# A change to a kernel

A Trainium2 kernel in raw Bass. Each change is traced through the code before it is run; then its result is given, and at the end why.

## The inputs

From the reference program:

~~~python
D_MODEL = 1024
BATCH = 1
SEQ = 256
DEPTH = 2
DEC_BATCH = 8
DEC_SEQ = 4
PAST_LEN = 2048
PAGE_SIZE = 128
MIX = D_MODEL
HEAD_DIM = 64
A_W = MIX // 4
B_W = (3 * MIX) // 8
C_W = MIX - A_W - B_W
A_DK = HEAD_DIM
A_DV = HEAD_DIM
A_HEADS = A_W // A_DV
B_BD = HEAD_DIM
B_BLOCKS = B_W // B_BD
C_DK = HEAD_DIM
C_DV = HEAD_DIM
C_HEADS = C_W // C_DV
LRU_C = 8.0
CONV_W = 4
CHUNK = 64
DN_CONV_CH = 2 * C_HEADS * C_DK + C_W
IN_SPLITS = (A_HEADS * A_DK, A_HEADS * A_DK, A_W, A_W, B_W, B_W,
             C_HEADS * C_DK, C_HEADS * C_DK, C_W, C_W, C_HEADS, C_HEADS)
N_IN = sum(IN_SPLITS)
PEER_HEADS = 8
PEER_DQ = 128
PEER_NKEYS = 128
PEER_TOPK = 16
PEER_N = PEER_NKEYS * PEER_NKEYS
PEER_BLOCK = 256
EPS = 1e-6
kernel_name = 'hymba_hgrn2_rglru_gdn_peer_step'
~~~

The reference program's inputs, by name, type and shape:

~~~text
x_prompt: float32 [1, 256, 1024]
x_sample: float32 [8, 4, 1024]
state_hgrn: float32 [2, 8, 4, 64, 64]
state_lru_h: float32 [2, 8, 384]
state_lru_conv: float32 [2, 8, 3, 384]
state_dn: float32 [2, 8, 6, 64, 64]
state_dn_conv: float32 [2, 8, 3, 1152]
c_prompt: float32 [1, 1024]
c_sample: float32 [8, 1024]
w_ada: float32 [2, 1024, 6144]
b_ada: float32 [2, 6144]
norm1_g: float32 [2, 1024]
norm2_g: float32 [2, 1024]
w_in: float32 [2, 1024, 3340]
lb_param: float32 [2, 256]
a_norm_g: float32 [2, 64]
lru_conv_w: float32 [2, 4, 384]
lru_conv_b: float32 [2, 384]
lru_wa: float32 [2, 6, 64, 64]
lru_ba: float32 [2, 384]
lru_wx: float32 [2, 6, 64, 64]
lru_bx: float32 [2, 384]
lru_L: float32 [2, 384]
dn_conv_w: float32 [2, 4, 1152]
dn_A_log: float32 [2, 6]
dn_dt_bias: float32 [2, 6]
dn_norm_g: float32 [2, 64]
w_out: float32 [2, 1024, 1024]
peer_wq: float32 [2, 1024, 1024]
peer_k1: float32 [2, 128, 64]
peer_k2: float32 [2, 128, 64]
peer_u: float32 [2, 16384, 1024]
peer_v: float32 [2, 16384, 1024]
final_norm_g: float32 [1024]
~~~

## The kernel

This version passes the check below. Parts that the changes do not touch are left out, as marked.

~~~python
from contextlib import ExitStack, contextmanager
import concourse.bass as bass
from concourse import mybir
F32 = mybir.dt.float32
BF16 = mybir.dt.bfloat16
F32R = mybir.dt.float32r
U32 = mybir.dt.uint32
ALU = mybir.AluOpType
ACT = mybir.ActivationFunctionType
AX = mybir.AxisListType.X
ds = bass.ds
P = 128
D = 1024
KD = D // P
DEPTH = 2
NP = 256
NB, NS = 8, 4
NT = NP + NB * NS
EPS = 1e-6
HD = 64
CONV = 4
A_PAIRS, B_TILES, C_PAIRS = 2, 3, 3
C_HEADS = 6
HEADS, NKEYS, TOPK = 8, 128, 16
RING = 3
PARTS = 3
IN_TILES = 26
SECTIONS = (3, 4, 2, 5, 0, 1)
# ... lines 29 to 32 left out
T_IN = 0
T_BETA = T_IN + IN_TILES
T_LOCAL0 = T_BETA + 1
T_GATE = T_LOCAL0 + LOCAL_T[0]
T_LOCAL1 = T_GATE + 1
T_HGRN = T_LOCAL1 + LOCAL_T[1]
T_OUT = T_HGRN + HGRN_T
T_QUERY = T_OUT + KD
# ... lines 41 to 46 stand in the diff
SIGM_Z = [2, 3]
GELU_Z = [11, 12, 13]
# ... lines 49 to 54 left out
SW = NP + NB * SS
SMALL = {}
_at = 0
# ... lines 58 to 64 stand in the diff
SMALL_W = _at
MIXC = {}
_at = 0
for _name, _n in (("block_ones", P), ("levels", 7 * P), ("tri", P), ("tri_s", 32), ("neg", P), ("neg_s", 32),
                  ("batch_cols", NB * 32), ("batch_rows", NB), ("block_rows", P // 8),
                  ("head_sum", 6 * 12), ("head_spread", 6 * P)):
# ... lines 71 to 77 stand in the diff
                  ("p_dc", 9 * 3), ("s_dc", 9 * NB * 3)):
    OUTS[_name] = (_at, _at + _n)
# ... lines 80 to 84 left out
    def __init__(self, eng, sem, base=0):
        self.eng, self.sem, self.base, self.n = eng, sem, base, 0
# ... lines 87 to 90 left out
class Steps:
    def __init__(self, eng, sem):
        self.eng, self.sem, self.n = eng, sem, 0
# ... lines 94 to 97 left out
    def wait(self, n):
        self.eng.wait_ge(self.sem, n)
# ... lines 100 to 102 left out
class Area:
    def __init__(self, tensor, at=0):
        self.tensor, self.at = tensor, at
    def take(self, *shape, dtype=None):
        n = 1
        for s in shape:
            n *= s
        ap = self.tensor[:, self.at:self.at + n]
        self.at += n
        assert self.at <= self.tensor.shape[1]
        if dtype is not None:
            ap = ap.bitcast(dtype)
        names = "abcd"[:len(shape)]
        if len(shape) > 1:
            ap = ap.rearrange(f"p ({' '.join(names)}) -> p {' '.join(names)}", **dict(zip(names, shape)))
        return ap
def spread(ap, axis, n):
    ap = ap.unsqueeze(axis)
    shape = list(ap.shape)
    shape[axis] = n
    return ap.broadcast_to(shape)
def batched(ap):
    return ap.rearrange("p k (b s) -> p k b s", b=NB)
@contextmanager
def signals(nc, names):
    with ExitStack() as ctx:
        sems = {n: ctx.enter_context(nc.semaphore(n)) for n in names.split()}
        yield sems
        for s in sems.values():
            nc.sync.sem_clear(s)
        nc.all_engine_barrier()
class Memory:
    def __init__(self, nc, ctx):
        def sb(name, shape, dtype=F32):
            return ctx.enter_context(nc.sbuf_tensor(name, shape, dtype))
# ... lines 138 to 140 left out
        self.keep = sb("keep", [P, KEEP_W])
        self.small = sb("small", [P, SMALL_W])
        self.mod = sb("mod", [P, 6 * KD, 1 + NB])
        self.gain = sb("gain", [P, 2, KD, 1 + NB])
# ... lines 145 to 158 stand in the diff
        self.mixc = a.take(MIXC_W)
        self.zact = a.take(14, NT)
        self.tok = a.take(3, 2 * C_HEADS)
# ... lines 162 to 168 left out
        self.after_local = a.at
        self.xb = a.take(B_TILES, XW)
# ... lines 171 to 178 stand in the diff
        self.best = t.take(2 * HEADS, TOPK)
        self.besti = t.take(2 * HEADS, TOPK, dtype=U32)
        self.bestf = t.take(2 * HEADS, TOPK)
        self.pos = t.take(HEADS * TOPK, dtype=U32)
# ... lines 183 to 188 stand in the diff
        return self.mixc[:, MIXC[name][0]:MIXC[name][1]]
    def out(self, name):
        return self.outs[:, OUTS[name][0]:OUTS[name][1]]
    def tile(self, n):
        return self.ring[:, n % RING, :].rearrange("p (k n) -> p k n", k=KD)
    def wait_tile(self, eng, n):
# ... lines 195 to 202 left out
def load_many(eng, m, stream, l, first, end):
    turns = (end - first) // RING
# ... lines 205 to 210 left out
def scale_shift(steps, m, which, ready):
# ... lines 212 to 214 left out
    at = product(0)
    for k in range(KD):
        hs = m.h[:, k, NP:NT].rearrange("p (b s) -> p b s", b=NB)
        steps.wait(at)
        gained = steps(v.tensor_tensor(hs, hs, spread(m.gain[:, which, k, 1:], 2, NS), ALU.mult))
        v.tensor_scalar(m.h[:, k, 0:NP], m.h[:, k, 0:NP], m.gain[:, which, k, 0:1], m.mod[:, shift + k, 0:1],
                        ALU.mult, ALU.add).then_inc(ready, 1)
        if k + 1 < KD:
            at = product(k + 1)
# ... lines 224 to 236 stand in the diff
    act.activation(m.square[:, k, :], m.x[:, k, :], ACT.Square).then_inc(ready, 1)
def sum_column(pe, m, k, out):
    return pe.matmul(out, m.ones, m.square[:, k, :], start=(k == 0), stop=(k == KD - 1))
def root_of_mean(act, m, sums):
    return act.activation(m.rms[:, :], sums, ACT.Sqrt, bias=m.eps, scale=1.0 / D)
# ... lines 242 to 250 left out
    eng.activation(m.parts[:, q % PARTS, 0, :], half_tile(m, t, half), ACT.Copy).then_inc(s["hi_ready"], 1)
def split_low(eng, m, s, first, g, j, half):
    t, q = first + j, 2 * j + half
    eng.wait_ge(s["hi_ready"], g * 2 * RING + (q + 1))
    eng.tensor_tensor(m.parts[:, q % PARTS, 1, :], half_tile(m, t, half), m.parts[:, q % PARTS, 0, :].bitcast(F32),
                      ALU.subtract).then_inc(m.done[t % RING] if half else s["lo_ready"], 1)
def wait_low(eng, m, s, first, g, j, half):
    t = first + j
    if half:
        eng.wait_ge(m.done[t % RING], g + (t // RING + 1))
    else:
# ... lines 262 to 274 stand in the diff
        for k in range(KD // 2):
            kk = half * KD // 2 + k
# ... lines 277 to 287 stand in the diff
def ada_product(pe, m, k, tile, ps):
    for j in range(4):
        mm = pe.matmul(ps[32 * j:32 * j + 32, 0:2 * P], m.cond[:, k, :], tile[:, 2 * P * j:2 * P * (j + 1)],
                       start=(k == 0), stop=(k == KD - 1))
# ... lines 292 to 294 left out
    for half in range(2):
        out = ps[:, 2 * P + 36 * half:2 * P + 36 * (half + 1)].rearrange("p (j c) -> p j c", j=4)
        mm = pe.matmul(out, rows[:, half * P:(half + 1) * P], corner, start=True, stop=True)
# ... lines 298 to 310 left out
def norm_gain(link, m, which, norm=None):
# ... lines 312 to 314 left out
def setup_block(nc, m, stream, x_in, c_in, keep_in):
    names = ("cond_loaded keep_loaded x_loaded cond_ready step squares_ready sums_ready root_ready rows_ready rows_out "
             "cols_ready cols_out")
    with signals(nc, names) as s, signals(nc, "ada_loaded0 ada_loaded1 ada_loaded2 ada_loaded3") as loaded, \
            nc.psum_tensor("ps_first", [P, 2, 512], F32) as ps, nc.psum_tensor("ps_sum", [P, 512], F32) as ps_sum, \
# ... lines 320 to 322 left out
        rows = Area(m.big, 2 * KD * D).take(2, 2 * P)
        first = KD * SECTIONS.index(0)
# ... lines 325 to 377 left out
def project_block(nc, m, l, hr, stream, small_in, mixc_in, state_in):
    names = ("small_loaded mixc_loaded states_loaded "
             "h_ready step z_out pads_ready hi_ready lo_ready parts_used h_hi h_lo")
    with signals(nc, names) as s, nc.psum_tensor("ps_z", [P, 4, 512], F32) as ps_z, \
            nc.psum_tensor("ps_tok", [P, 512], F32) as tok_ps, nc.Block() as block:
# ... lines 383 to 394 left out
            act.sem_inc(s["parts_used"], PARTS)
# ... lines 396 to 435 left out
        def _(v):
            steps = Steps(v, s["step"])
            def low(k):
                v.wait_ge(s["h_hi"], k + 1)
                v.tensor_tensor(hr[:, 1, k, :], m.h[:, k, :], hr[:, 0, k, :].bitcast(F32), ALU.subtract).then_inc(s["h_lo"], 1)
# ... lines 441 to 450 left out
        @block.tensor
        def _(pe):
# ... lines 453 to 459 stand in the diff
                for k in range(KD):
                    mm = pe.matmul(tok_ps[0:b - a, 12 * t:12 * t + 12], m.h[:, k, a:b], w[:, k, 0:12],
                                   start=(k == 0), stop=(k == KD - 1))
            mm.then_inc(m.done[T_BETA % RING], 1)
def local_block(nc, m, l, stream, ps_mod):
# ... lines 465 to 467 left out
    with signals(nc, names) as s, nc.psum_tensor("ps_q", [P, 6, 512], F32) as ps, nc.Block() as block:
# ... lines 469 to 487 left out
        rows = f.take(2 * P)
# ... lines 489 to 653 left out
def hgrn_block(nc, m, l, stream, ps_mod):
    C = 8
    BLOCKS = NP // C
# ... lines 657 to 661 left out
    with signals(nc, names) as s, nc.psum_tensor("ps_sums", [P, 3, 512], F32) as ps_sums, \
            nc.psum_tensor("ps_outer", [P, 4, 512], F32) as ps_outer, nc.Block() as block:
        f = Area(m.big, m.after_local)
        lb = f.take(A_PAIRS)
# ... lines 666 to 672 stand in the diff
        qt = f.take(A_PAIRS, NT)
# ... lines 674 to 681 left out
        after = f.take(A_PAIRS, BLOCKS, HD)
# ... lines 683 to 849 left out
            link(ve.tensor_scalar(lb, lb, m.par("lb_on"), None, ALU.mult))
# ... lines 851 to 919 left out
def delta_block(nc, m, l):
# ... lines 921 to 925 left out
    with signals(nc, names) as s, nc.psum_tensor("ps_1", [P, 1024], F32) as ps1, \
            nc.psum_tensor("ps_2", [P, 1024], F32) as ps2, nc.psum_tensor("ps_3", [P, 1024], F32) as ps3, \
            nc.psum_tensor("ps_4", [P, 1024], F32) as ps4, nc.Block() as block:
# ... lines 929 to 952 left out
        state = f.take(C_PAIRS, HD)
# ... lines 954 to 1208 left out
def output_block(nc, m, l, hr, stream, small_out, state_out):
# ... lines 1210 to 1213 left out
    HALF = KD // 2
    with signals(nc, names) as s, nc.psum_tensor("ps_w", [P, 8, 512], F32) as ps, nc.Block() as block:
        f = Area(m.big, m.free)
        sq = f.take(5, NT)
        tmp = f.take(KD, NB * NS)
# ... lines 1219 to 1228 left out
        def _(act):
# ... lines 1230 to 1232 left out
            act.activation(norm, ps[0:12, 4, 0:NT], ACT.Sqrt, bias=m.eps[0:12, :], scale=1.0 / HD).then_inc(s["root_ready"], 1)
            for k in range(KD):
                act.wait_ge(s["x_ready"], 2 * k + 2)
                square_column(act, m, k, s["squares2"])
            act.wait_ge(s["sums2"], 1)
# ... lines 1238 to 1244 stand in the diff
                    act.wait_ge(s["query_ready"], i + 1)
                else:
                    m.wait_done(act, T_QUERY + KD - 1)
                act.activation(m.query[:, h, :], ps[:, h, 0:NT], ACT.Copy).then_inc(s["query_out"], 1)
        @block.vector
        def _(v):
# ... lines 1251 to 1253 left out
            def gated(n):
                t = tiles[n]
                gate = m.zact[:, 6 + t, :] if t < 2 else m.zact[:, 11 + t - 5, :]
# ... lines 1257 to 1266 left out
            steps = Steps(v, s["step"])
# ... lines 1268 to 1273 left out
            v.wait_ge(s["x_ready"], 2 * KD)
            v.wait_ge(s["root2"], 1)
            inverse = steps(v.reciprocal(m.rms[:, :], m.rms[:, :]))
            steps.wait(inverse)
            for k in scale_shift(steps, m, 1, s["h_ready"]):
                pass
# ... lines 1280 to 1286 stand in the diff
            def half_product(half, first, end):
                for i in range(first, end):
# ... lines 1289 to 1328 left out
            for k in range(KD):
# ... lines 1330 to 1332 left out
                for i in range(HEADS):
                    h = (i + 1) % HEADS
                    mm = pe.matmul(ps[:, h, 0:NT], m.ring[:, t % RING, h * P:(h + 1) * P], m.h[:, k, :],
                                   start=(k == 0), stop=(k == KD - 1))
                    if k == KD - 1 and i < HEADS - 1:
# ... lines 1338 to 1348 stand in the diff
        def _(sp):
            load_many(sp, m, stream, l, T_U + RING, T_V + RING)
        @block.tensor
# ... lines 1352 to 1369 stand in the diff
            act.sem_inc(s["act_out"], RING)
# ... lines 1371 to 1381 stand in the diff
                gelu(g, j)
                split_high(act, m, s, T_U, g, j + 2, 1)
# ... lines 1384 to 1387 left out
            scores(1)
            tile(0, 0)
# ... lines 1390 to 1398 stand in the diff
        def _(pool):
# ... lines 1400 to 1421 stand in the diff
                link(v.tensor_tensor(c, spread(b[:, 0, :, :], 3, TOPK), spread(b[:, 1, :, :], 2, TOPK), ALU.add))
                score = m.sel[r, 2, tt, :].rearrange("p (h k) -> p h k", h=HEADS)
# ... lines 1424 to 1431 stand in the diff
                    link(v.tensor_copy(m.posf[r, :], m.posp[r, :]))
                    link(v.tensor_tensor(m.hit[r, :, :], spread(m.posf[r, :], 2, TOPK), spread(m.iota[r, 0:TOPK], 1, HEADS * TOPK),
                                         ALU.is_equal))
                    keys = m.bestf[r, side * HEADS:(side + 1) * HEADS, :]
# ... lines 1436 to 1461 stand in the diff
                act.activation(second[:, g, :, :], second[:, g, :, :], ACT.Square).then_inc(s["square_ready"], 1)
                act.wait_ge(s["square_ready"], q)
                act.activation(second[:, g, :, :], second[:, g, :, :], ACT.Relu, bias=m.ones[:, 0:1], scale=-1.0).then_inc(
# ... lines 1465 to 1469 left out
        def _(pe):
            pe.sem_inc(s["gate_ps"], SETS)
            for kind in range(3):
# ... lines 1473 to 1480 stand in the diff
                    pe.wait_ge(s["weighted"], i * SETS + (g + 1))
                    pe.wait_ge(s["second_ready"], i * SETS + (g + 1))
                    for c in range(GROUP):
                        if c % 2 == 0:
                            pe.wait_ge(s["first_ready"], i * (TURN // 2) + (g * GROUP // 2 + c // 2 + 1))
# ... lines 1486 to 1488 left out
        def _(pool):
            pool.wait_ge(s["turned_out"], 3)
            with pool.Fori(0, TURNS) as i:
                for g in range(SETS):
                    pool.wait_ge(s["gate_ps"], i * SETS + (g + 1))
                    pool.tensor_tensor(second[:, g, :, :], spread(m.iota, 1, GROUP),
                                       spread(selT[:, 1, ds(i * TURN + g * GROUP, GROUP)], 2, P),
                                       ALU.subtract).then_inc(s["distance_ready"], 1)
# ... lines 1497 to 1506 stand in the diff
                set_ = g % SETS
                v.wait_ge(s["gate_ps"], i * SETS + (g + 1))
# ... lines 1509 to 1517 left out
                v.tensor_tensor(a, a, ps_g[:, g, :, :].rearrange("p t e -> p e t"), ALU.mult).then_inc(s["weighted"], 1)
# ... lines 1519 to 1523 left out
            for g in range(SETS):
# ... lines 1525 to 1549 stand in the diff
                    hi, lo = part(m, 2 * j + half, 0), part(m, 2 * j + half, 1)
                    pe.wait_ge(s["hi_ready"], g * 2 * RING + (2 * j + half + 1))
                    for side in range(2):
# ... lines 1553 to 1571 stand in the diff
            act.sem_inc(s["parts_used"], PARTS)
            def tile(g, j):
                act.wait_ge(s["parts_used"], g * 2 * RING + (2 * j + PARTS - 2))
# ... lines 1575 to 1595 stand in the diff
            v.memset(zeros[:, :], 0.0).then_inc(s["zeroed"], 1)
# ... lines 1597 to 1607 stand in the diff
    with signals(nc, "y_ready saved") as s, nc.Block() as block:
# ... lines 1609 to 1614 left out
        def _(sp):
            for q in range(4):
                k = slice(2 * q, 2 * q + 2)
# ... lines 1618 to 1624 stand in the diff
        with nc.Fori(0, DEPTH) as l:
            with nc.sbuf_tensor("x_parts", [P, 2, KD, NT], F32R) as hr:
                project_block(nc, m, l, hr, stream, small_in, mixc_in, state_in)
            with nc.psum_tensor("ps_mod", [P, 512], F32) as ps_mod:
# ... lines 1629 to 1639 stand in the diff
        final_block(nc, m, y_out)
def host_layout(a):
# ... lines 1642 to 1646 left out
    stream = np.zeros((DEPTH, TILES, P, D), f)
    for n, section in enumerate(SECTIONS):
        rows = a["w_ada"].reshape(DEPTH, KD, P, 6, D)[:, :, :, section]
# ... lines 1650 to 1653 left out
    gate = stream[:, T_GATE].reshape(DEPTH, P, 8, P)
    for g, name in enumerate(("lru_wa", "lru_wx")):
        for t in range(B_TILES):
            for r in range(2):
                rows = slice(r * HD, (r + 1) * HD)
# ... lines 1659 to 1664 left out
    small = np.zeros((DEPTH, P, SMALL_W), f)
    def put(name, value):
        small[:, :, SMALL[name][0]:SMALL[name][1]] = value
# ... lines 1668 to 1672 left out
    first = np.concatenate([bias[0][:, :2 * KD], feat(a["norm1_g"])[0]], 1)
# ... lines 1674 to 1683 left out
    put("a_log", a["dn_A_log"][:, None, :])
    put("dt_bias", a["dn_dt_bias"][:, None, :])
# ... lines 1686 to 1691 stand in the diff
        put(name, a[key].reshape(DEPTH, NB, CONV - 1, n, P).transpose(0, 4, 3, 1, 2).reshape(DEPTH, P, -1))
    mixc = np.zeros((P, MIXC_W), f)
# ... lines 1694 to 1710 left out
    for n in range(6):
        for r in range(2):
# ... lines 1713 to 1725 stand in the diff
def host_outputs(r):
    import numpy as np
# ... lines 1728 to 1753 left out
~~~

## The check

Each version is built for the chip and then run in the instruction-level simulator with its race detector on. The run must end, and the outputs must be finite and agree with the reference within bounds. A version can fail by a data race, a semaphore race, a deadlock, NaN or inf, wrong values, a read of memory that it has not written, or a refusal by the build. The simulator fills memory that was never written with NaN and refuses most reads of bytes that still belong to an earlier tile. The race detector takes semaphore waits and drains, with what follows from them, as order. Queue order serves between TensorE's matmuls and transposes, except in the row-tile case below; on another engine it does not order a compute instruction's write after an earlier compute instruction's read, whatever the distance. It also counts as data races, when nothing orders them, two engines on one PSUM bank and 32-partition quadrant, reads included; two matmuls from different row tiles of one tiling mode into one bank and quadrant; and two Pool instructions in which different Q7 cores both read or both write the same 16 partitions, the cores being counted from each operand's start partition. A wait on an engine's compute instruction covers its earlier compute instructions. Most reads of SBUF or PSUM bytes last written under another tensor's name are refused, padding included.

## Change 1, to the kernel above

~~~diff
--- before.py
+++ after.py
@@ -41,6 +41,8 @@
 T_U = T_QUERY + KD
 T_V = T_U + NKEYS
 TILES = T_V + NKEYS
+TOPK_TILES = 90
+BIG = 36736
 OUT_K = (2, 3, 4, 0, 1, 5, 6, 7)
 SILU_Z = [0, 1, 6, 7, 23, 24, 25]
 PLAIN_Z = [4, 5, 8, 9, 10, 14, 15, 16, 17, 18, 19, 20, 21, 22]
@@ -58,7 +60,7 @@
 for _name, _n in (("norm1", KD), ("norm2", KD), ("b_ada", 6 * KD), ("lru_w", B_TILES * CONV), ("lru_b", B_TILES),
                   ("dn_w", 9 * CONV), ("ba", B_TILES), ("bx", B_TILES), ("lru_L", B_TILES), ("a_norm", 1),
                   ("dn_norm", 1), ("a_log", C_HEADS), ("dt_bias", C_HEADS), ("final", KD), ("lb", DEPTH * A_PAIRS),
-                  ("lb_on", 1), ("keys", NKEYS), ("lru_h", B_TILES * NB),
+                  ("lb_on", 1), ("keys", NKEYS), ("row_base", 2), ("lru_h", B_TILES * NB),
                   ("lru_conv", B_TILES * NB * (CONV - 1)), ("dn_conv", 9 * NB * (CONV - 1))):
     SMALL[_name] = (_at, _at + _n)
     _at += _n
@@ -71,7 +73,11 @@
     MIXC[_name] = (_at, _at + _n)
     _at += _n
 MIXC_W = _at
-KEEP_W = 3 * P + 1 + 3 * KD
+NSAMP = NB * NS
+FOLD = P // NSAMP
+SLOTS = HEADS * TOPK // FOLD
+KEEP_W = 3 * P + 1 + 3 * KD + NSAMP
+TOPK_GROUPS = ((0, P), (P, P), (NP, NSAMP))
 OUTS = {}
 _at = 0
 for _name, _n in (("p_h", B_TILES), ("s_h", B_TILES * NB), ("p_lc", B_TILES * 3), ("s_lc", B_TILES * NB * 3),
@@ -145,14 +151,15 @@
         self.cond = sb("cond", [P, KD, COND])
         self.rms = sb("rms", [P, NT])
         self.sel = sb("sel", [P, 3, 3, HEADS * TOPK])
-        self.big = sb("big", [P, NKEYS * NT])
-        self.act = self.big[:, :].rearrange("p (e t) -> p e t", t=NT)
+        self.big = sb("big", [P, BIG])
+        self.act = self.big[:, 0:NKEYS * NP].rearrange("p (e t) -> p e t", t=NP)
         self.ident = self.keep[:, 0:P]
         self.ones = self.keep[:, P:2 * P]
         self.iota = self.keep[:, 2 * P:3 * P]
         self.eps = self.keep[:, 3 * P:3 * P + 1]
         self.first_bias = self.keep[:, 3 * P + 1:3 * P + 1 + 2 * KD]
-        self.first_norm = self.keep[:, 3 * P + 1 + 2 * KD:KEEP_W]
+        self.first_norm = self.keep[:, 3 * P + 1 + 2 * KD:3 * P + 1 + 3 * KD]
+        self.folded = self.keep[:, 3 * P + 1 + 3 * KD:KEEP_W]
         self.loaded = [ctx.enter_context(nc.semaphore(f"tile_loaded{i}")) for i in range(RING)]
         self.done = [ctx.enter_context(nc.semaphore(f"tile_done{i}")) for i in range(RING)]
         a = Area(self.big)
@@ -171,8 +178,8 @@
         self.xc = a.take(9, XW)
         self.square = a.take(KD, NT)
         self.free = a.at
-        self.h = Area(self.big, NKEYS * NT - KD * NT).take(KD, NT)
-        t = Area(self.big, 80 * NT)
+        self.h = Area(self.big, BIG - KD * NT).take(KD, NT)
+        t = Area(self.big, TOPK_TILES * NP)
         self.query = t.take(HEADS, NT)
         self.score = t.take(3, 2 * HEADS, NKEYS)
         self.cand = t.take(HEADS, TOPK * TOPK)
@@ -183,6 +190,13 @@
         self.posp = t.take(HEADS * TOPK, dtype=U32)
         self.posf = t.take(HEADS * TOPK)
         self.hit = t.take(HEADS * TOPK, TOPK)
+        t = Area(self.big, NKEYS * NP)
+        self.rows = t.take(2, D)
+        self.tokens = t.take(D)
+        self.u_row = t.take(SLOTS, dtype=U32)
+        self.v_row = t.take(SLOTS, dtype=U32)
+        self.weight = t.take(SLOTS)
+        self.dot = t.take(SLOTS)
     def par(self, name):
         return self.small[:, SMALL[name][0]:SMALL[name][1]]
     def mix(self, name):
@@ -224,13 +238,15 @@
         steps.wait(gained)
         v.tensor_tensor(hs, hs, spread(m.mod[:, shift + k, 1:], 2, NS), ALU.add).then_inc(ready, 1)
         yield k
+def residual_prompt(v, m, which, k, psum, ready):
+    gate = (3 * which + 2) * KD + k
+    v.scalar_tensor_tensor(m.x[:, k, 0:NP], psum, m.mod[:, gate, 0:1], m.x[:, k, 0:NP], ALU.mult, ALU.add).then_inc(ready, 1)
 def residual(steps, m, which, k, psum, tmp, ready):
     v, gate = steps.eng, (3 * which + 2) * KD + k
     t = tmp[:, k, :].rearrange("p (b s) -> p b s", b=NB)
     gated = steps(v.tensor_tensor(t, psum[:, NP:NT].rearrange("p (b s) -> p b s", b=NB),
                                   spread(m.mod[:, gate, 1:], 2, NS), ALU.mult))
-    v.scalar_tensor_tensor(m.x[:, k, 0:NP], psum[:, 0:NP], m.mod[:, gate, 0:1], m.x[:, k, 0:NP],
-                           ALU.mult, ALU.add).then_inc(ready, 1)
+    residual_prompt(v, m, which, k, psum[:, 0:NP], ready)
     steps.wait(gated)
     v.tensor_tensor(m.x[:, k, NP:NT], m.x[:, k, NP:NT], tmp[:, k, :], ALU.add).then_inc(ready, 1)
 def square_column(act, m, k, ready):
@@ -262,13 +278,17 @@
         eng.wait_ge(s["lo_ready"], g * RING + (j + 1))
 def each_tile(eng, first, end, body):
     assert first % RING == 0
-    turns = end // RING
-    with eng.Fori(first // RING, turns) as g:
+    start, turns = first // RING, end // RING
+    if turns - start == 1:
         for j in range(RING):
-            body(g, j)
+            body(start, j)
+    elif turns > start:
+        with eng.Fori(start, turns) as g:
+            for j in range(RING):
+                body(g, j)
     for n in range(turns * RING, end):
         body(turns, n % RING)
-def split_product(pe, m, s, first, g, j, hr, out, columns=None):
+def split_product(pe, m, s, first, g, j, hr, out, tokens, columns=None):
     for half in range(2):
         hi, lo = part(m, 2 * j + half, 0), part(m, 2 * j + half, 1)
         pe.wait_ge(s["hi_ready"], g * 2 * RING + (2 * j + half + 1))
@@ -277,11 +297,11 @@
             if columns is not None:
                 pe.wait_ge(columns, kk + 1)
             for side in range(2):
-                pe.matmul(out, hi[:, k, :], hr[:, side, kk, :], start=(kk + side == 0), stop=False)
+                pe.matmul(out, hi[:, k, :], hr[:, side, kk, 0:tokens], start=(kk + side == 0), stop=False)
         wait_low(pe, m, s, first, g, j, half)
         for k in range(KD // 2):
             kk = half * KD // 2 + k
-            mm = pe.matmul(out, lo[:, k, :], hr[:, 0, kk, :], start=False, stop=(kk == KD - 1))
+            mm = pe.matmul(out, lo[:, k, :], hr[:, 0, kk, 0:tokens], start=False, stop=(kk == KD - 1))
         mm.then_inc(s["parts_used"], 1)
 def ada_index(i):
     return T_LOCAL0 + i if i < LOCAL_T[0] else T_LOCAL1 + i - LOCAL_T[0]
@@ -453,7 +473,7 @@
             for n in range(IN_TILES):
                 if n >= 4:
                     pe.wait_ge(s["z_out"], n - 3)
-                split_product(pe, m, s, T_IN, 0, n, hr, ps_z[:, n % 4, 0:NT], s["h_lo"] if n == 0 else None)
+                split_product(pe, m, s, T_IN, 0, n, hr, ps_z[:, n % 4, 0:NT], NT, s["h_lo"] if n == 0 else None)
             m.wait_tile(pe, T_BETA)
             w = m.tile(T_BETA)
             for t, (a, b) in enumerate(((0, 128), (128, 256), (256, 288))):
@@ -666,7 +686,7 @@
         omlb = f.take(A_PAIRS)
         gate = [None] + [f.take(A_PAIRS, NT) for _ in range(1, C)]
         key = f.take(A_PAIRS, NT)
-        q = f.take(A_PAIRS, NT)
+        q = m.zact[:, 9:11, :]
         start0 = f.take(A_PAIRS, NT)
         start1 = f.take(A_PAIRS, NT)
         since = f.take(A_PAIRS, NT)
@@ -1238,7 +1258,7 @@
             root_of_mean(act, m, ps[:, 0, 0:NT]).then_inc(s["root2"], 1)
             for k in range(KD):
                 act.wait_ge(s["h_ready"], 2 * k + 2)
-                act.activation(hr[:, 0, k, :], m.h[:, k, :], ACT.Copy).then_inc(s["h_hi"], 1)
+                act.activation(hr[:, 0, k, :], m.h[:, k, 0:NP], ACT.Copy).then_inc(s["h_hi"], 1)
             for i in range(HEADS):
                 h = (i + 1) % HEADS
                 if i < HEADS - 1:
@@ -1280,7 +1300,7 @@
             v.wait_ge(s["h_ready"], 2 * KD)
             for k in range(KD):
                 v.wait_ge(s["h_hi"], k + 1)
-                last = steps(v.tensor_tensor(hr[:, 1, k, :], m.h[:, k, :], hr[:, 0, k, :].bitcast(F32), ALU.subtract))
+                last = steps(v.tensor_tensor(hr[:, 1, k, :], m.h[:, k, 0:NP], hr[:, 0, k, :].bitcast(F32), ALU.subtract))
             steps.wait(last)
         @block.tensor
         def _(pe):
@@ -1338,11 +1358,8 @@
                         mm.then_inc(s["query_ready"], 1)
                 mm.then_inc(m.done[t % RING], 1)
 def experts_block(nc, m, l, hr, stream):
-    TT = 96
-    TURNS = NKEYS // RING
-    HALF = TURNS * 5 // 8
-    assert HALF * RING <= 80
-    names = "step score_ps score_out found act_out hi_ready lo_ready parts_used"
+    assert TOPK_TILES % RING == 0
+    names = "step score_ps score_out found act_out hi_ready lo_ready parts_used tokens_ps tokens_out folded"
     with signals(nc, names) as s, nc.psum_tensor("ps_s", [P, 2048], F32) as ps_s, \
             nc.psum_tensor("ps_u", [P, RING, 512], F32) as ps_u, nc.Block() as block:
         @block.sync
@@ -1352,18 +1369,24 @@
         def _(pe):
             def tile(g, j):
                 pe.wait_ge(s["act_out"], g * RING + (j + 1))
-                split_product(pe, m, s, T_U, g, j, hr, ps_u[:, j, 0:NT])
+                split_product(pe, m, s, T_U, g, j, hr, ps_u[:, j, 0:NP], NP)
             assert RING == 3
-            for tt in range(3):
+            for tt, (t0, n) in enumerate(TOPK_GROUPS):
                 if tt:
                     pe.wait_ge(s["score_out"], tt)
                 for h in range(HEADS):
                     for side in range(2):
                         r, c = side * 64, (side * HEADS + h) * NKEYS
-                        mm = pe.matmul(ps_s[0:TT, c:c + NKEYS], m.query[r:r + 64, h, tt * TT:(tt + 1) * TT],
+                        mm = pe.matmul(ps_s[0:n, c:c + NKEYS], m.query[r:r + 64, h, t0:t0 + n],
                                        m.par("keys")[r:r + 64, :], start=True, stop=True)
                 mm.then_inc(s["score_ps"], 1)
                 tile(0, tt)
+            pe.wait_ge(s["score_out"], 3)
+            for k in range(KD):
+                for q in range(FOLD):
+                    mm = pe.matmul(ps_s[q * NSAMP:(q + 1) * NSAMP, k * P:(k + 1) * P], m.h[:, k, NP:NT], m.ident,
+                                   start=True, stop=True)
+            mm.then_inc(s["tokens_ps"], 1)
             each_tile(pe, RING, NKEYS, tile)
         @block.scalar
         def _(act):
@@ -1371,11 +1394,12 @@
             act.sem_inc(s["parts_used"], PARTS)
             def scores(tt):
                 act.wait_ge(s["score_ps"], tt + 1)
-                act.activation(m.score[0:TT, tt, :, :].rearrange("p a b -> p (a b)"), ps_s[0:TT, :], ACT.Copy).then_inc(
+                n = TOPK_GROUPS[tt][1]
+                act.activation(m.score[0:n, tt, :, :].rearrange("p a b -> p (a b)"), ps_s[0:n, :], ACT.Copy).then_inc(
                     s["score_out"], 1)
             def gelu(g, j):
                 act.wait_ge(s["parts_used"], g * 2 * RING + (2 * (j + 1) + PARTS))
-                act.activation(m.act[:, ds(g * RING + j, 1), :].squeeze(1), ps_u[:, j, 0:NT],
+                act.activation(m.act[:, ds(g * RING + j, 1), :].squeeze(1), ps_u[:, j, 0:NP],
                                ACT.Gelu_apprx_tanh).then_inc(s["act_out"], 1)
             def tile(g, j):
                 split_high(act, m, s, T_U, g, j + 2, 0)
@@ -1390,9 +1414,11 @@
             scores(2)
             tile(0, 1)
             tile(0, 2)
-            each_tile(act, RING, HALF * RING, tile)
+            each_tile(act, RING, TOPK_TILES, tile)
             act.wait_ge(s["found"], 3)
-            each_tile(act, HALF * RING, NKEYS - 2, tile)
+            act.wait_ge(s["tokens_ps"], 1)
+            act.activation(m.tokens, ps_s[:, 0:D], ACT.Copy).then_inc(s["tokens_out"], 1)
+            each_tile(act, TOPK_TILES, NKEYS - 2, tile)
             for n in (NKEYS - 2, NKEYS - 1):
                 gelu(n // RING, n % RING)
         @block.gpsimd
@@ -1400,22 +1426,24 @@
             def tile(g, j):
                 for half in range(2):
                     split_low(pool, m, s, T_U, g, j, half)
-            each_tile(pool, 0, NKEYS, tile)
+            def first_half(g, j):
+                split_low(pool, m, s, T_U, g, j, 0)
+            each_tile(pool, 0, TOPK_TILES, tile)
+            each_tile(pool, TOPK_TILES, NKEYS, first_half)
         @block.vector
         def _(v):
             link = Chain(v, s["step"])
-            sides = m.score[0:TT, :, :, :]
-            r = slice(0, TT)
             def top16(values, best, index):
                 link(v.max(best[:, 0:8], values))
                 v.max_index(index[:, 0:8], best[:, 0:8], values)
                 link(v.match_replace(values, best[:, 0:8], values, -3.4e38))
                 link(v.max(best[:, 8:16], values))
                 link(v.max_index(index[:, 8:16], best[:, 8:16], values))
-            for tt in range(3):
+            for tt, (_, rows) in enumerate(TOPK_GROUPS):
+                r = slice(0, rows)
                 v.wait_ge(s["score_out"], tt + 1)
                 for n in range(2 * HEADS):
-                    top16(sides[:, tt, n, :], m.best[r, n, :], m.besti[r, n, :])
+                    top16(m.score[r, tt, n, :], m.best[r, n, :], m.besti[r, n, :])
                 link(v.tensor_copy(m.bestf[r, :, :], m.besti[r, :, :]))
                 b = m.best[r, :, :].rearrange("p (s h) k -> p s h k", s=2)
                 c = m.cand[r, :, :].rearrange("p h (a b) -> p h a b", a=TOPK)
@@ -1424,8 +1452,9 @@
                 pos = m.pos[r, :].rearrange("p (h k) -> p h k", h=HEADS)
                 for h in range(HEADS):
                     top16(m.cand[r, h, :], score[:, h, :], pos[:, h, :])
+                v.wait_ge(s["tokens_ps"], 1)
                 link(v.tensor_tensor(m.posf[r, :].rearrange("p (h k) -> p h k", h=HEADS), score,
-                                     score[:, :, 0:1].broadcast_to([TT, HEADS, TOPK]), ALU.subtract))
+                                     score[:, :, 0:1].broadcast_to([rows, HEADS, TOPK]), ALU.subtract))
                 link(v.tensor_copy(m.sel[r, 2, tt, :], m.posf[r, :]))
                 for side, op, arg in ((0, ALU.logical_shift_right, 4), (1, ALU.bitwise_and, 15)):
                     link(v.tensor_single_scalar(m.posp[r, :], m.pos[r, :], arg, op))
@@ -1436,26 +1465,44 @@
                     hit = m.hit[r, :, :].rearrange("p (h k) a -> p h k a", h=HEADS)
                     link(v.tensor_tensor(hit, hit, spread(keys, 2, TOPK), ALU.mult))
                     link(v.tensor_reduce(m.sel[r, side, tt, :], m.hit[r, :, :], AX, ALU.add))
-                v.sem_inc(s["found"], 1)
+                if tt < 2:
+                    v.sem_inc(s["found"], 1)
+            r = slice(0, NSAMP)
+            first, second = m.sel[r, 0, 2, :], m.sel[r, 1, 2, :]
+            base = m.par("row_base")
+            link(v.scalar_tensor_tensor(m.posf[r, :], first, float(NKEYS), second, ALU.mult, ALU.add))
+            link(v.tensor_scalar(m.posf[r, :], m.posf[r, :], base[r, 0:1], None, ALU.add))
+            for q in range(FOLD):
+                v.tensor_copy(m.u_row[q * NSAMP:(q + 1) * NSAMP, :], m.posf[r, q * SLOTS:(q + 1) * SLOTS]).then_inc(s["folded"], 1)
+            v.wait_ge(s["folded"], FOLD)
+            link(v.scalar_tensor_tensor(m.posf[r, :], second, float(NKEYS), first, ALU.mult, ALU.add))
+            link(v.tensor_scalar(m.posf[r, :], m.posf[r, :], base[r, 1:2], None, ALU.add))
+            for q in range(FOLD):
+                v.tensor_copy(m.v_row[q * NSAMP:(q + 1) * NSAMP, :], m.posf[r, q * SLOTS:(q + 1) * SLOTS]).then_inc(s["folded"], 1)
+            v.wait_ge(s["folded"], 2 * FOLD)
+            v.sem_inc(s["found"], 1)
+            def second_half(g, j):
+                v.wait_ge(s["lo_ready"], g * RING + (j + 1))
+                split_low(v, m, s, T_U, g, j, 1)
+            each_tile(v, TOPK_TILES, NKEYS, second_half)
 def gates_block(nc, m, l):
-    TT = 96
     GROUP = 4
-    TURN = 12
+    TURN = 16
     SETS = TURN // GROUP
-    TURNS = NT // TURN
-    names = "step exp_ready gates_ready turned turned_out first_ready distance_ready square_ready second_ready gate_ps weighted"
-    with signals(nc, names) as s, nc.sbuf_tensor("selT", [P, 3, NT], F32) as selT, \
-            nc.sbuf_tensor("onehot", [P, 2, SETS, GROUP, P], F32) as onehot, nc.psum_tensor("ps_t", [P, 2, 512], F32) as ps_t, \
+    TURNS = NP // TURN
+    names = "step folded exp_ready gates_ready turned turned_out first_ready distance_ready square_ready second_ready gate_ps weighted"
+    with signals(nc, names) as s, nc.sbuf_tensor("selT", [P, 3, NP], F32) as selT, \
+            nc.sbuf_tensor("onehot", [P, SETS, GROUP, P], F32) as second, nc.psum_tensor("ps_t", [P, 2, 512], F32) as ps_t, \
             nc.psum_tensor("ps_g", [P, SETS, GROUP, P], F32) as ps_g, nc.Block() as block:
-        e = m.sel[0:TT, 2, :, :].rearrange("p t (h k) -> p t h k", h=HEADS)
-        total = m.rms[0:TT, 0:3 * HEADS].rearrange("p (t h) -> p t h", h=HEADS)
-        first, second = onehot[:, 0, :, :, :], onehot[:, 1, :, :, :]
+        kinds = ((slice(0, P), slice(0, 2)), (slice(0, NSAMP), slice(2, 3)))
+        first = m.rows.rearrange("p a b -> p (a b)").rearrange("p (s g e) -> p s g e", s=SETS, g=GROUP)
         @block.scalar
         def _(act):
-            act.activation(m.sel[0:TT, 2, :, :], m.sel[0:TT, 2, :, :], ACT.Exp).then_inc(s["exp_ready"], 1)
+            for r, t in kinds:
+                act.activation(m.sel[r, 2, t, :], m.sel[r, 2, t, :], ACT.Exp).then_inc(s["exp_ready"], 1)
             for kind in range(3):
                 act.wait_ge(s["turned"], kind + 1)
-                act.activation(selT[:, kind, :], ps_t[:, kind % 2, 0:NT], ACT.Copy).then_inc(s["turned_out"], 1)
+                act.activation(selT[:, kind, :], ps_t[:, kind % 2, 0:NP], ACT.Copy).then_inc(s["turned_out"], 1)
             def group(i, g):
                 q = i * SETS + (g + 1)
                 act.wait_ge(s["distance_ready"], q)
@@ -1473,8 +1520,8 @@
                 if kind == 2:
                     pe.wait_ge(s["turned_out"], 1)
                     pe.wait_ge(s["gates_ready"], 1)
-                for tt in range(3):
-                    mm = pe.transpose(ps_t[:, kind % 2, tt * TT:(tt + 1) * TT], m.sel[0:TT, kind, tt, :], m.ident[0:TT, 0:TT])
+                for tt in range(2):
+                    mm = pe.transpose(ps_t[:, kind % 2, tt * P:(tt + 1) * P], m.sel[:, kind, tt, :], m.ident)
                 mm.then_inc(s["turned"], 1)
             with pe.Fori(0, TURNS) as i:
                 for g in range(SETS):
@@ -1497,10 +1544,18 @@
         @block.vector
         def _(v):
             link = Chain(v, s["step"])
-            v.wait_ge(s["exp_ready"], 1)
-            link(v.tensor_reduce(total, e, AX, ALU.add))
-            link(v.reciprocal(total, total))
-            v.tensor_tensor(e, e, spread(total, 3, TOPK), ALU.mult).then_inc(s["gates_ready"], 1)
+            for n, (r, t) in enumerate(kinds):
+                e = m.sel[r, 2, t, :].rearrange("p t (h k) -> p t h k", h=HEADS)
+                total = m.rms[r, HEADS * t.start:HEADS * t.stop].rearrange("p (t h) -> p t h", h=HEADS)
+                v.wait_ge(s["exp_ready"], n + 1)
+                link(v.tensor_reduce(total, e, AX, ALU.add))
+                link(v.reciprocal(total, total))
+                v.tensor_tensor(e, e, spread(total, 3, TOPK), ALU.mult).then_inc(s["gates_ready"], 1)
+            v.wait_ge(s["gates_ready"], 2)
+            for q in range(FOLD):
+                v.tensor_copy(m.weight[q * NSAMP:(q + 1) * NSAMP, :],
+                              m.sel[0:NSAMP, 2, 2, q * SLOTS:(q + 1) * SLOTS]).then_inc(s["folded"], 1)
+            v.wait_ge(s["folded"], FOLD)
             v.wait_ge(s["turned_out"], 3)
             v.sem_inc(s["weighted"], SETS)
             def onehots(i, g):
@@ -1525,25 +1580,32 @@
                 if g + 1 < SETS:
                     onehots(TURNS - 1, g + 1)
                 weigh(TURNS - 1, g)
-def combine_block(nc, m, l, stream):
+def combine_block(nc, m, l, stream, u_rows):
     AHEAD = 3
     assert RING % AHEAD == 0 and PARTS == 3
+    TURNS = NKEYS // RING
+    HALF = SLOTS // 2
+    DOT, ADD = 1, 2 + HALF
+    assert ADD + HALF <= TURNS - 3
     names = ("step zeroed summed hi_ready lo_ready parts_used act_hi act_lo x_ready squares_ready sums_ready root_loaded "
-             "root_ready")
-    with signals(nc, names) as s, nc.psum_tensor("ps_y", [P, 8, 512], F32) as ps, \
-            nc.sbuf_tensor("act_parts", [P, AHEAD, 2, NT], F32R) as act_parts, \
-            nc.sbuf_tensor("zeros", [P, NT], BF16) as zeros, \
-            nc.sbuf_tensor("gated", [P, KD, NB * NS], F32) as tmp, nc.Block() as block:
+             "root_ready fetched0 fetched1 row_used0 row_used1 dots_ready act_ready weighted samples_ready samples_summed")
+    with signals(nc, names) as s, nc.psum_tensor("ps_y", [P, KD, NP], F32) as ps, \
+            nc.psum_tensor("ps_n", [P, 512], F32) as ps_n, nc.psum_tensor("ps_m", [P, 512], F32) as ps_m, \
+            nc.sbuf_tensor("act_parts", [P, AHEAD, 2, NP], F32R) as act_parts, \
+            nc.sbuf_tensor("zeros", [P, 512], BF16) as zeros, \
+            nc.sbuf_tensor("gated", [P, KD, NSAMP], F32) as tmp, nc.Block() as block:
         def column(g, j):
             return m.act[:, ds(g * RING + j, 1), :].squeeze(1)
+        def pair(k):
+            return ps[:, 2 * k:2 * k + 2, :]
         @block.sync
         def _(sp):
             load_many(sp, m, stream, l, T_V + RING, TILES)
         @block.tensor
         def _(pe):
             pe.wait_ge(s["zeroed"], 1)
-            for k in range(KD):
-                pe.matmul(ps[:, k, 0:NT], zeros[:, 0:P], zeros[:, :], start=True, stop=False)
+            for k in range(KD // 2):
+                pe.matmul(pair(k), zeros[:, 0:P], zeros[:, :], start=True, stop=False)
             def tile(g, j):
                 pe.wait_ge(s["act_hi"], g * RING + (j + 1))
                 for half in range(2):
@@ -1553,19 +1615,25 @@
                         if side and half == 0:
                             pe.wait_ge(s["act_lo"], g * RING + (j + 1))
                         for k in range(KD // 2):
-                            pe.matmul(ps[:, half * KD // 2 + k, 0:NT], hi[:, k, :], act_parts[:, j % AHEAD, side, :],
+                            pe.matmul(ps[:, half * KD // 2 + k, :], hi[:, k, :], act_parts[:, j % AHEAD, side, :],
                                       start=False, stop=False)
                     wait_low(pe, m, s, T_V, g, j, half)
                     for k in range(KD // 2):
-                        mm = pe.matmul(ps[:, half * KD // 2 + k, 0:NT], lo[:, k, :], act_parts[:, j % AHEAD, 0, :],
+                        mm = pe.matmul(ps[:, half * KD // 2 + k, :], lo[:, k, :], act_parts[:, j % AHEAD, 0, :],
                                        start=False, stop=False)
                     mm.then_inc(s["parts_used"], 1)
-            each_tile(pe, 0, NKEYS, tile)
+            each_tile(pe, 0, RING * (TURNS - 2), tile)
+            pe.wait_ge(s["samples_ready"], 1)
             for k in range(KD):
-                pe.matmul(ps[:, k, 0:NT], zeros[:, 0:P], zeros[:, :], start=False, stop=True).then_inc(s["summed"], 1)
+                mm = pe.matmul(ps_m[:, NSAMP * k:NSAMP * (k + 1)], m.tokens[:, k * P:(k + 1) * P], m.folded,
+                               start=True, stop=True)
+            mm.then_inc(s["samples_summed"], 1)
+            each_tile(pe, RING * (TURNS - 2), NKEYS, tile)
+            for k in range(KD // 2):
+                pe.matmul(pair(k), zeros[:, 0:P], zeros[:, :], start=False, stop=True).then_inc(s["summed"], 1)
             for k in range(KD):
                 pe.wait_ge(s["squares_ready"], k + 1)
-                mm = sum_column(pe, m, k, ps[:, 0, 0:NT])
+                mm = sum_column(pe, m, k, ps_n[:, 0:NT])
             mm.then_inc(s["sums_ready"], 1)
         @block.scalar
         def _(act):
@@ -1575,21 +1643,40 @@
                 act.activation(act_parts[:, j % AHEAD, 0, :], column(g, j), ACT.Copy).then_inc(s["act_hi"], 1)
                 for half in range(2):
                     split_high(act, m, s, T_V, g, j, half)
-            each_tile(act, 0, NKEYS, tile)
+            each_tile(act, 0, RING * (DOT + HALF), tile)
+            act.wait_ge(s["dots_ready"], 1)
+            act.activation(m.dot, m.dot, ACT.Gelu_apprx_tanh).then_inc(s["act_ready"], 1)
+            each_tile(act, RING * (DOT + HALF), NKEYS, tile)
             act.activation(m.rms[:, 0:1], m.eps, ACT.Sqrt).then_inc(s["root_loaded"], 1)
             act.wait_ge(s["root_loaded"], 1)
             for k in range(KD):
-                act.wait_ge(s["x_ready"], 2 * k + 2)
+                act.wait_ge(s["x_ready"], k + 2)
                 square_column(act, m, k, s["squares_ready"])
             act.wait_ge(s["sums_ready"], 1)
-            root_of_mean(act, m, ps[:, 0, 0:NT]).then_inc(s["root_ready"], 1)
+            root_of_mean(act, m, ps_n[:, 0:NT]).then_inc(s["root_ready"], 1)
         @block.gpsimd
         def _(pool):
             def tile(g, j):
                 pool.wait_ge(s["act_hi"], g * RING + (j + 1))
                 pool.tensor_tensor(act_parts[:, j % AHEAD, 1, :], column(g, j), act_parts[:, j % AHEAD, 0, :].bitcast(F32),
                                    ALU.subtract).then_inc(s["act_lo"], 1)
-            each_tile(pool, 0, NKEYS, tile)
+            def fetch(table, index, slot):
+                used = slot // 2 if table is u_rows else HALF + slot // 2
+                if used:
+                    pool.wait_ge(s[f"row_used{slot % 2}"], used)
+                pool.indirect_dma_start(m.rows[:, slot % 2, :], None, table,
+                                        bass.IndirectOffsetOnAxis(ap=index[:, slot % SLOTS:slot % SLOTS + 1], axis=0)).then_inc(
+                    s[f"fetched{slot % 2}"], 16)
+            v_rows = stream.rearrange("l t p d -> (l t p) d")
+            for turn in range(TURNS):
+                for j in range(RING):
+                    tile(turn, j)
+                    for table, index, at in ((u_rows, m.u_row, DOT), (v_rows, m.v_row, ADD)):
+                        if j == 0 and 0 <= turn - at < HALF:
+                            fetch(table, index, 2 * (turn - at) + 1)
+                        if j == 2 and 0 <= turn + 1 - at < HALF:
+                            fetch(table, index, 2 * (turn + 1 - at))
+            each_tile(pool, RING * TURNS, NKEYS, tile)
         @block.vector
         def _(v):
             steps = Steps(v, s["step"])
@@ -1597,11 +1684,48 @@
             def tile(g, j):
                 for half in range(2):
                     split_low(v, m, s, T_V, g, j, half)
-            each_tile(v, 0, NKEYS, tile)
+            def tile_dot(g, j):
+                tile(g, j)
+                if j:
+                    q = j - 1
+                    v.wait_ge(s[f"fetched{q}"], (g - (DOT - 1)) * 16)
+                    v.scalar_tensor_tensor(m.rows[:, q, :], m.rows[:, q, :], 1.0, m.tokens, ALU.mult, ALU.mult,
+                                           accum_out=m.dot[:, ds((g - DOT) * 2 + q, 1)]).then_inc(s[f"row_used{q}"], 1)
+            def tile_add(g, j):
+                tile(g, j)
+                if j:
+                    q = j - 1
+                    v.wait_ge(s[f"fetched{q}"], (g - (ADD - HALF - 1)) * 16)
+                    if q:
+                        v.wait_ge(s["row_used0"], g - (ADD - HALF - 1))
+                    else:
+                        v.wait_ge(s["row_used1"], g - (ADD - HALF))
+                    v.scalar_tensor_tensor(m.tokens, m.rows[:, q, :], m.dot[:, ds((g - ADD) * 2 + q, 1)], m.tokens,
+                                           ALU.mult, ALU.add).then_inc(s[f"row_used{q}"], 1)
+            each_tile(v, 0, RING * DOT, tile)
+            each_tile(v, RING * DOT, RING * (DOT + HALF), tile_dot)
+            for q in range(2):
+                v.wait_ge(s[f"row_used{q}"], HALF)
+            v.sem_inc(s["dots_ready"], 1)
+            v.memset(m.tokens, 0.0).then_inc(s["weighted"], 1)
+            each_tile(v, RING * (DOT + HALF), RING * (DOT + HALF) + RING, tile)
+            v.wait_ge(s["act_ready"], 1)
+            v.tensor_tensor(m.dot, m.dot, m.weight, ALU.mult).then_inc(s["weighted"], 1)
+            v.wait_ge(s["weighted"], 2)
+            each_tile(v, RING * ADD, RING * (ADD + HALF), tile_add)
+            v.wait_ge(s["row_used1"], 2 * HALF)
+            v.sem_inc(s["samples_ready"], 1)
+            each_tile(v, RING * (ADD + HALF), RING * (TURNS - 1), tile)
+            v.wait_ge(s["samples_summed"], 1)
+            gate = 5 * KD
+            gated = steps(v.tensor_tensor(batched(tmp), batched(ps_m[:, 0:KD * NSAMP].rearrange("p (k t) -> p k t", k=KD)),
+                                          spread(m.mod[:, gate:gate + KD, 1:], 3, NS), ALU.mult))
+            steps.wait(gated)
+            v.tensor_tensor(m.x[:, :, NP:NT], m.x[:, :, NP:NT], tmp[:, :, :], ALU.add).then_inc(s["x_ready"], 1)
+            each_tile(v, RING * (TURNS - 1), NKEYS, tile)
             for k in range(KD):
-                v.wait_ge(s["summed"], k + 1)
-                residual(steps, m, 1, k, ps[:, k, :], tmp, s["x_ready"])
-            v.wait_ge(s["x_ready"], 2 * KD)
+                v.wait_ge(s["summed"], k // 2 + 1)
+                residual_prompt(v, m, 1, k, ps[:, k, :], s["x_ready"])
             v.wait_ge(s["root_ready"], 1)
             steps.wait(steps(v.reciprocal(m.rms[:, :], m.rms[:, :])))
 def final_block(nc, m, y_out):
@@ -1618,7 +1742,7 @@
                 sp.wait_ge(s["y_ready"], 2 * q + 2)
                 sp.dma_start(y_out[:, k, :], m.h[:, k, :]).then_inc(s["saved"], 16)
             sp.wait_ge(s["saved"], 64)
-def build(nc, stream, small_in, mixc_in, keep_in, state_in, x_in, c_in, y_out, small_out, state_out):
+def build(nc, stream, u_rows, small_in, mixc_in, keep_in, state_in, x_in, c_in, y_out, small_out, state_out):
     with ExitStack() as ctx:
         m = Memory(nc, ctx)
         setup_block(nc, m, stream, x_in, c_in, keep_in)
@@ -1629,11 +1753,11 @@
                 local_block(nc, m, l, stream, ps_mod)
                 hgrn_block(nc, m, l, stream, ps_mod)
             delta_block(nc, m, l)
-            with nc.sbuf_tensor("h_parts", [P, 2, KD, NT], F32R) as hr:
+            with nc.sbuf_tensor("h_parts", [P, 2, KD, NP], F32R) as hr:
                 output_block(nc, m, l, hr, stream, small_out, state_out)
                 experts_block(nc, m, l, hr, stream)
             gates_block(nc, m, l)
-            combine_block(nc, m, l, stream)
+            combine_block(nc, m, l, stream, u_rows)
             for sem in m.loaded + m.done:
                 nc.sync.sem_clear(sem)
             nc.all_engine_barrier()
@@ -1686,6 +1810,8 @@
     put("final", a["final_norm_g"].reshape(KD, P).T[None])
     put("lb", np.concatenate([a["lb_param"][n].reshape(A_PAIRS, P).T for n in range(DEPTH)], 1)[None])
     put("lb_on", (np.arange(DEPTH) > 0).astype(f)[:, None, None])
+    layer = np.arange(DEPTH)
+    put("row_base", np.stack([layer * NKEYS * NKEYS, (layer * TILES + T_V) * P], 1)[:, None, :])
     put("keys", np.concatenate([a["peer_k1"], a["peer_k2"]], 2).transpose(0, 2, 1))
     put("lru_h", a["state_lru_h"].reshape(DEPTH, NB, B_TILES, P).transpose(0, 3, 2, 1).reshape(DEPTH, P, -1))
     for name, key, n in (("lru_conv", "state_lru_conv", B_TILES), ("dn_conv", "state_dn_conv", 9)):
@@ -1713,13 +1839,14 @@
             heads_of[r * HD:(r + 1) * HD, n, 2 * n + r] = 1
     const("head_sum", heads_of.reshape(P, -1))
     const("head_spread", heads_of.transpose(2, 1, 0).reshape(12, -1))
-    keep = np.concatenate([np.eye(P), np.ones((P, P)), np.tile(np.arange(P), (P, 1)), np.full((P, 1), EPS), first], 1).astype(f)
+    keep = np.concatenate([np.eye(P), np.ones((P, P)), np.tile(np.arange(P), (P, 1)), np.full((P, 1), EPS), first,
+                           np.tile(np.eye(NSAMP), (FOLD, 1))], 1).astype(f)
     def heads(v, n):
         return v.reshape(DEPTH, NB, n, 2, HD, HD).transpose(0, 3, 4, 2, 1, 5).reshape(DEPTH, P, -1)
     state = np.concatenate([heads(a["state_hgrn"], A_PAIRS), heads(a["state_dn"], C_PAIRS)], 2)
     x = np.concatenate([a["x_prompt"].reshape(NP, D), a["x_sample"].reshape(NB * NS, D)], 0)
     c = np.concatenate([a["c_prompt"], a["c_sample"], np.zeros((COND - 1 - NB, D), f)], 0)
-    return {"stream": stream, "small": small, "mixc": mixc, "keep": keep, "state": np.ascontiguousarray(state),
+    return {"stream": stream, "u_rows": a["peer_u"].reshape(-1, D), "small": small, "mixc": mixc, "keep": keep, "state": np.ascontiguousarray(state),
             "x": np.ascontiguousarray(x.reshape(NT, KD, P).transpose(2, 1, 0)),
             "c": np.ascontiguousarray(c.reshape(COND, KD, P).transpose(2, 1, 0))}
 OUTPUTS = {"y": (P, KD, NT), "small_out": (DEPTH, P, OUTS_W), "state_out": (DEPTH, P, STATE_W)}
~~~

### Trace

1. Hunks, in order.
- Constants: `TOPK_TILES = 90`, `BIG = 36736`; a two-column `row_base` in `small`; 32 more columns in `keep`.
- `Memory`: `big` shrinks, `act` holds NP tokens, `h` moves, and `rows`, `tokens`, `u_row`, `v_row`, `weight`, `dot` are laid from word 32768.
- Helpers: `residual_prompt`, a static form in `each_tile`, a `tokens` argument in `split_product`.
- hgrn: `q` becomes `m.zact[:, 9:11, :]`.
- Output: `hr` holds NP columns.
- Experts: top-k groups of 128, 128, 32; sample rows transposed into `ps_s`; row indices built; half 1 of tiles 90 up moves from Pool to Vector.
- Gates: TURN 16, SETS 4, `first` placed in `m.rows`, `weight` folded.
- Combine: `ps` becomes [P, 8, 256], with `ps_n` and `ps_m`; Pool gathers rows, Vector forms dots and sums.
- Host: `u_rows`, `row_base`, the folded identity.

2. Layout of `big`, in words. `query` 23040–25344, `score` to 31488, `cand` to 33536, `best` to 33792, `besti` to 34048, `bestf` to 34304, `pos` to 34432, `posp` to 34560, `posf` to 34688, `hit` to 36736, which is exactly BIG. `h` starts at 36736 − 2304 = 34432. `rows` is 32768–34816, `tokens` to 35840, `u_row`, `v_row`, `weight`, `dot` 32 words each to 35968. SLOTS is 128/4 = 32.

3. Is `h` overwritten before PE transposes it? `posp`, `posf` and `hit` lie on `h`, and `v.wait_ge(s["tokens_ps"], 1)` stands before the first `posf` write. `top16` stays at or below `pos`, ending at 34432. PE reads no `h` after that increment. ACT writes `tokens` over `hit` only after `found` 3, which Vector raises behind the `folded` wait. `u_row` and `v_row` lie on `hit`, whose last read is a linked reduce. ACT writes act rows 0–89 before `found`, up to word 23040, just below `query`.

4. Deadlock around `tokens_ps`? PE needs `score_out` 3 after tile(0,2). ACT gives it in `scores(2)`, before any `found` wait. Vector then advances without tiles 90 up, so ACT's `found` wait ends.

5. Transposing matmuls: `ps_s[q*32:(q+1)*32, k*P:(k+1)*P]` are column tiles of full-K matmuls, not different row tiles. Each is a closed single matmul, so a later `first_mm` clears only bits, as the Trainium skill's PSUM page states. ACT has left `ps_s`, by `score_out` 3.

6. Half 1 moves to Vector. Tile 90 is g=30, j=0: Vector waits `lo_ready` 91, Pool's half 0 of that tile, which also covers Pool's earlier increments of `m.done`. The ring slot is thus released after both halves. `parts` slot q is reused at q+3 by the other engine: PE's `parts_used`, then ACT's `hi_ready`, order that write. Last tiles 126 and 127 come as body(42, 0) and body(42, 1), on all four engines.

7. Indices. `u_row` is first·128 + second + layer·16384; `v_row` is second·128 + first + (l·TILES + T_V)·128. All are far below 2^24, so fp32 is exact. The v layout needs act partition = first and column = second; the host lines and the gate matmul are left out, but `second` compares iota with `selT[:, 1]`, and `"p t e -> p e t"` puts the moving index on e. This agrees. The `posf` rewrite after the `u_row` copies follows a `folded` wait, and partitions move by whole quadrants.

8. Gates. `first` takes 4·4·128 = 2048 words, exactly `rows`; `weight` at 35904 is outside it. PSUM is 2 + 4 banks. PE's `gates_ready` 1 is the 128-row increment, the only one kinds 0–1 of the token groups need; `weight` waits for 2. `selT` is filled to 256 columns by two transposes. `total` uses rms columns 0–16 and 16–24.

9. Combine PSUM: `ps` 4 banks, plus `ps_n` and `ps_m`. `pair(k)` with `start=True` clears a full bank and sets all 512 columns; later halves accumulate with `start=False`. `ps_m` has eight closed columns groups of 32. Vector's `summed` wait k//2+1 holds reads off the bank still being closed, and `sum_column` now writes `ps_n`. The out shape [P, 2, 256] against [P, 512] moving has equal counts.

10. Gathers, with HALF 16, DOT 1, ADD 18. Pool turn 0, j=2 fetches u slot 0; Vector at g=1, j=1 waits `fetched0` 16. Turn 1, j=0 fetches slot 1; Vector at j=2 waits `fetched1` 16. Middle, turn 8, j=2: slot 16 waits `row_used0` 8, which dots at g=1..8 give; those need Pool only through tile (8,1), already issued. Last u: turn 16, slot 31, waiting `row_used1` 15. One DMA per semaphore is in flight, so the DMA page's warning on shared counts does not apply.

11. Sums. Turn 17, j=2 fetches v slot 0 after `row_used0` 16. At g=18, q=0 waits `fetched0` 17·16 and `row_used1` 16; q=1 waits `row_used0` 17, so `tokens` is chained. At g=19, q=0 waits `row_used1` 17. At g=33 the waits are 32·16, met by 16 + 16 fetches. `memset` of `tokens` follows both `row_used` waits at 16; `weighted` 2 covers it and the multiply.

12. Does ACT's `dots_ready` wait stall? It stands after tile 50; Vector's dots end at tile 50. `act_ready` is waited after Vector's turn 17, tiles 51–53, which ACT issues after its gelu. `samples_ready` is raised after tile 101, PE waits after 119. Vector waits `samples_summed` after tile 122, while PE needs only tiles to 119 for it.

13. Sample residual: `spread(m.mod[:, gate:gate+KD, 1:], 3, NS)` is [P, 8, 8, 4], three free dimensions, with one PSUM input. It gives one `x_ready`; ACT's k+2 is that plus k+1 prompt increments. The removed `x_ready` wait is covered through `root_ready`.

14. hgrn `q` in zact 9:11. Output gates read zact 6, 7 and 11–13 only. Rows 8–10 then appear to be the B gate, spent in `local_block`. Whether anything live is kept there is in lines left out, so nothing is shown against it. `f.take` is bounded by an assert and hgrn gives up 576 words while BIG loses 128.

15. Operands: `scalar_tensor_tensor` with `accum_out` into one `dot` column and a [P, 1] pointer scalar, all SBUF from partition 0. The index tiles are uint32 and the gather is issued from Pool, which the skill names for indirect DMA. SBUF demand mostly falls.

16. No fault was found. The riskiest new access is `tokens`, `u_row` and `hit` sharing the bytes of `h`; `v.wait_ge(s["tokens_ps"], 1)` together with ACT's `found` wait closes it. What remains is the unseen use of zact 9–10 and builder checks. The forecast is a pass.

Verdict before the run: it passes the check (chance of passing: 77 in 100).

### Result

The version failed with a semaphore race.

~~~text
SemaphoreRace: Pool (I-8023) drains, which waits for semaphore $107 fetched0 to reach 1024, the software DGE's count for the DMAs it queued on it, but the semaphore is at 512 after being decremented or cleared without a dma_reset: on hardware Pool is still waiting (dma_reset the semaphore before clearing it).
~~~

## Trying a fix

The message says that a Pool drain waits for `fetched0` to reach 1024, the software DGE's own count, while the semaphore stands at 512. `combine_block` gives `fetched0` 16 u fetches and 16 v fetches in a layer, each worth 16: 512. When the block ends, `signals` runs `nc.sync.sem_clear(s)`, which zeroes the semaphore but not the DGE's count. In the second layer the count reaches 1024 and the semaphore only 512. The change set this off with `pool.indirect_dma_start`, whose `then_inc` uses a semaphore cleared per layer. `fetched1` has the same arithmetic. One repair is to reset the DGE's record before the clear. Pool queued these DMAs, so it issues both instructions for these two semaphores, in that order, ahead of the barrier already in `signals`.

~~~diff
--- before.py
+++ after.py
@@ -131,10 +131,14 @@
     return ap.rearrange("p k (b s) -> p k b s", b=NB)
 @contextmanager
-def signals(nc, names):
+def signals(nc, names, queued=()):
     with ExitStack() as ctx:
         sems = {n: ctx.enter_context(nc.semaphore(n)) for n in names.split()}
         yield sems
-        for s in sems.values():
-            nc.sync.sem_clear(s)
+        for n, s in sems.items():
+            if n in queued:
+                nc.gpsimd.dma_reset(range(s.num, s.num + 1))
+                nc.gpsimd.sem_clear(s)
+            else:
+                nc.sync.sem_clear(s)
         nc.all_engine_barrier()
 class Memory:
@@ -1590,5 +1594,5 @@
     names = ("step zeroed summed hi_ready lo_ready parts_used act_hi act_lo x_ready squares_ready sums_ready root_loaded "
              "root_ready fetched0 fetched1 row_used0 row_used1 dots_ready act_ready weighted samples_ready samples_summed")
-    with signals(nc, names) as s, nc.psum_tensor("ps_y", [P, KD, NP], F32) as ps, \
+    with signals(nc, names, ("fetched0", "fetched1")) as s, nc.psum_tensor("ps_y", [P, KD, NP], F32) as ps, \
             nc.psum_tensor("ps_n", [P, 512], F32) as ps_n, nc.psum_tensor("ps_m", [P, 512], F32) as ps_m, \
             nc.sbuf_tensor("act_parts", [P, AHEAD, 2, NP], F32R) as act_parts, \
~~~

Both fetch semaphores then start each layer at zero together with the DGE's count, so the second layer's drain expects 512 and finds 512. Vector has waited for every fetch before the block ends, and the barrier holds the next layer behind the clears. `dma_reset` is given a range of one semaphore number; the risk is the handle's attribute `num`, or an order that the race detector wants between reset and clear. A wrong value that the first fault hid is less likely. Chance of passing: 70 in 100.

The patched version passed the check.

The run confirms that, with `dma_reset` and `sem_clear` issued by Pool for both fetch semaphores, the check finds no semaphore race, data race or wrong value; the patched version was not run on a chip. This cures the fault: the kept count and the semaphore restart together. No overlap of the change is given up, since the clears stand outside the block, before a barrier that was already there. Whether either semaphore alone needed the reset was not tested, and no other printed place needs the same mending.

## Why change 1 failed

The deciding rule comes from the message: the software DGE keeps its own count of the increments it has queued, and a clear without a `dma_reset` before it leaves that count standing. Before the change no printed line queued a DMA from Pool on a semaphore that `signals` clears; the loads of `load_many` are issued in `@block.sync`. By the message a chip's Pool would still be waiting, a hang; it was not run.

The trace in hindsight. Step 10 went wrong by stopping early: "One DMA per semaphore is in flight, so the DMA page's warning on shared counts does not apply." That sentence is true, but the step treated the overlap in flight as the only hazard. Step 11 even reached 32·16, yet no step asked what happens to that value at the end of `signals` or on the second trip of `nc.Fori(0, DEPTH)`. The printed lines show the clear between two sets of software DMAs with no `dma_reset`; the rule about the kept count was needed as well, and the message supplied it. Step 16 was therefore wrong that only zact 9–10 and builder checks remained.

Step 6 is also false in one detail: tiles 126 and 127 do not come as `body(42, 0)` and `body(42, 1)` on all four engines. ACT's `each_tile` stops at `NKEYS - 2`; there those two tiles get a separate `gelu` loop, and their `split_high` calls come two tiles earlier, with `j + 2`.

To carry over. When a change adds DMAs issued from Pool, follow their completion semaphore past its last wait, to its clear and its next use, in a loop or not: if it is cleared without a `dma_reset` first, the software DGE's running count no longer matches it.
